# A change to a kernel

A Trainium2 kernel in Tile. Each change is traced through the code before it is run; then its result is given, and at the end why.

## The inputs

From the reference program:

~~~python
D_MODEL = 1024
BATCH = 1
SEQ = 256
DEPTH = 2
HEAD_DIM = 64
N_MIXERS = 2
DSW_GROUPS = ((128, 1), (512, 4), (2048, 16))
DSW_N_GROUPS = len(DSW_GROUPS)
DSW_HEADS_PER_GROUP = D_MODEL // (2 * HEAD_DIM)
DSW_HEADS = DSW_N_GROUPS * DSW_HEADS_PER_GROUP
DSW_OUT_WIDTH = DSW_HEADS_PER_GROUP * HEAD_DIM
MOBA_HEADS = D_MODEL // HEAD_DIM
MOBA_BLOCK = 256
MOBA_TOPK = 3
MOBA_Q_CHUNK = 32
D_FF = 4 * D_MODEL
REL_BUCKETS = 32
REL_MAX_DISTANCE = 2048
BIAS_HEADS = max(DSW_HEADS, MOBA_HEADS)
N_A_LAYERS = (DEPTH + 1) // 2
N_B_LAYERS = DEPTH // 2
EPS = 1e-6
NEG = -1e30
SCALE = HEAD_DIM ** -0.5
CTX_LEN = 256
GRID_W = 64
ROPE_THETA = 10000.0
QBLK = 128
A_HEADS = (D_MODEL // 2) // HEAD_DIM
A_KV_HEADS = A_HEADS // 4
A_WIDTH = A_HEADS * HEAD_DIM
B_WIDTH = D_MODEL - A_WIDTH
CONV_WIDTH = 31
AB_IN = A_WIDTH + 2 * A_KV_HEADS * HEAD_DIM + 2 * B_WIDTH
C_HEADS = (D_MODEL // 2) // HEAD_DIM
C_KV_HEADS = C_HEADS // 4
C_WIDTH = C_HEADS * HEAD_DIM
WINDOW = 128
def setup_inputs(seed=0):
    out = dict(first_inputs(seed))
    for name, value in second_inputs(seed + 1).items():
        if name != "x":
            out[name + "_2"] = value
    return out
def setup_inputs(seed=0):
    import zlib
    import numpy as np
    out = dict(_drawn_inputs(seed))
    spreads = {}
    factors = {'norm_mix': 4.647,
     'norm_ffn': 3.232,
     'a_q_gain': 8.0,
     'a_k_gain': 8.0,
     'b_q_gain': 8.0,
     'b_k_gain': 8.0,
     'ctx_2': 3.723,
     'mod_b_2': 2.802,
     'ln1_g_2': 8.0,
     'ln2_g_2': 5.759,
     'q_norm_a_2': 8.0,
     'k_norm_a_2': 8.0,
     'conv_b_2': 8.0,
     'conv_ln_g_2': 8.0,
     'conv_ln_b_2': 8.0,
     'q_norm_c_2': 8.0,
     'k_norm_c_2': 22.826,
     'sink_c_2': 8.0,
     'pool_scale_2': 8.0,
     'rt_grp_b_2': 8.0,
     'rt_exp_b_2': 8.0}
    for name, (base, spread) in spreads.items():
        noise = np.random.default_rng([zlib.crc32(name.encode()), seed]).standard_normal(out[name].shape)
        drawn = base * np.exp(spread * noise) if base else spread * noise
        out[name] = jnp.asarray(drawn.astype(out[name].dtype))
    for name, factor in factors.items():
        out[name] = (out[name] * factor).astype(out[name].dtype)
    return out
~~~

## The kernel

This version passes the check below. Parts that the changes do not touch are left out, as marked.

~~~python
import heapq
import math
from contextlib import ExitStack
import numpy as np
import concourse.bass as bass
import concourse.tile as tile
from concourse import mybir
F32 = mybir.dt.float32
F32R = mybir.dt.float32r
I32 = mybir.dt.int32
AF = mybir.ActivationFunctionType
OP = mybir.AluOpType
# ... lines 13 to 19 left out
NE = 32
RING = 5
SPLITS = 4
# ... lines 23 to 102 left out
def body(tc, d, dump=None):
    nc = tc.nc
    es = ExitStack()
    with es:
        const = es.enter_context(tc.tile_pool(name="const", bufs=1))
        small = es.enter_context(tc.tile_pool(name="small", bufs=4))
        dram = es.enter_context(tc.tile_pool(name="scratch", bufs=1, space=DRAM))
        pA = es.enter_context(tc.tile_pool(name="pA", bufs=6, space=PSUM))
        pT = es.enter_context(tc.tile_pool(name="pT", bufs=2, space=PSUM))
        ring = es.enter_context(tc.tile_pool(name="ring", bufs=RING))
        es.enter_context(tc.manual_schedule())
# ... lines 114 to 181 left out
        class Splits:
            def __init__(self, pool, first, last, n=SPLITS, skip=(), engine=nc.vector):
                self.pool, self.next, self.last, self.skip, self.engine = pool, first, last, skip, engine
                self.queue = []
                self.subs = []
                self.pos = 0
                self.hold = False
                self.held = 0
                for _ in range(n):
                    self.emit()
# ... lines 192 to 195 left out
            def emit(self):
                if self.hold:
# ... lines 198 to 219 left out
        def gemm(sp, xs, tiles, specs, psum_of, done, start=True, stop=True, late=False, free=True):
            j0 = sp.pos
            for i, t in enumerate(tiles):
                j = j0
                for c, n, ksubs in specs:
# ... lines 225 to 227 left out
                    for ks in ksubs:
# ... lines 229 to 236 left out
                        last_use = free and i == len(tiles) - 1
# ... lines 238 to 247 left out
        def gemm_all(sp, xs, tiles, n, ksubs, done):
            ps = [acc() for _ in tiles]
            view = lambda i: ps[i][:, :n]
            m, nk = 0, sum(len(ks) for ks in ksubs)
            for ks in ksubs:
                sub = sp.subs[sp.pos]
                sp.pos += 1
                for i, t in enumerate(tiles):
# ... lines 256 to 262 left out
            done([view(i) for i in range(len(tiles))])
        K8 = [[0, 1], [2, 3], [4, 5], [6, 7]]
        K4 = [[0, 1], [2, 3]]
        KP = [[4, 5], [6, 7], [0, 1], [2, 3]]
# ... lines 267 to 287 left out
        def table_of_roots():
            nc.scalar.activation(small.tile([128, 1], F32, name="sd"), epsc, AF.Sqrt)
# ... lines 290 to 294 left out
        class Normed:
            def __init__(self, l, parts=None, wk=None):
                self.l, self.parts, self.wk = l, parts, wk
                self.whole = None
                self.todo = {}
# ... lines 300 to 311 left out
            def start(self, src, t4, xn=None, later=None):
                for f in self.steps(src, t4, xn, False):
                    f()
                if later is not None:
                    defer(later, lambda: self.need(t4))
# ... lines 317 to 320 left out
            def finish(self, xn, t4):
                s, t = TILES[t4]
                ts = slice(t * 128, (t + 1) * 128)
                for k2 in range(2):
# ... lines 325 to 336 left out
                    if s in self.parts:
                        hi, lo = [h[:, 4 * k2:4 * k2 + 4, ts] for h in self.parts[s]]
                        nc.scalar.activation(hi, f, AF.Copy)
                        nc.gpsimd.tensor_tensor(lo, f, hi.bitcast(F32), op=OP.subtract)
            def __call__(self, k, t4):
                self.need(t4)
                s, t = TILES[t4]
                return [h[:, k, t * 128:(t + 1) * 128] for h in self.parts[s]]
        class Gained:
            def __init__(self, pool, gain):
                self.pool, self.gain = pool, gain
                self.hi = pool.tile([128, 8, 256], F32R, name="hi")
                self.lo = pool.tile([128, 8, 256], F32R, name="lo")
                self.ss, self.r, self.todo = {}, {}, {}
            def start(self, t, h, later):
# ... lines 352 to 355 left out
                defer(later, lambda: self.need(t, h))
# ... lines 357 to 396 left out
        class Mod:
            def __init__(self, pool, fring):
                self.pool, self.fring = pool, fring
                self.mb = []
                for j in range(2):
                    t = pool.tile([128, 512], F32, name=f"mb{j}")
                    nc.gpsimd.memset(t, 0.0)
                    self.mb.append(t)
                self.list = [(l, n) for l in range(2) for n in range(12)]
                self.i = 0
                self.todo = None
                self.load()
# ... lines 409 to 419 left out
            def step(self):
# ... lines 421 to 433 left out
                self.todo = lambda: self.rest(l, n, ms)
# ... lines 435 to 439 left out
            def rest(self, l, n, ms):
                q = trp()
                if n // 2 in KIND:
                    for j in range(4):
                        nc.tensor.matmul(q[:, 2 * j:2 * j + 2], ms[:, j * 128:(j + 1) * 128], selT, start=True, stop=True)
                    k0 = 4 * (n % 2)
                    nc.vector.tensor_copy(modT[:, l, KIND[n // 2], k0:k0 + 4, :],
                                          q[:, 0:8].rearrange("p (k s) -> p k s", s=2))
                    if n // 2 in (1, 4):
                        i, c0 = (0, C_LN1) if n // 2 == 1 else (1, C_LN2)
                        for s in range(2):
                            nc.vector.scalar_tensor_tensor(
                                scl[:, l, i, s, k0:k0 + 4], modT[:, l, 2 * i + 1, k0:k0 + 4, s], 1.0,
                                cols[:, c0 + 8 * l + k0:c0 + 8 * l + k0 + 4], op0=OP.add, op1=OP.mult)
                else:
                    nc.tensor.matmul(q[0:2, :], selT, ms, start=True, stop=True)
                    g = self.pool.tile([2, 512], F32, name="grow")
                    nc.scalar.activation(g, q[0:2, :], AF.Copy)
                    nc.gpsimd.dma_start(gd[l, (n // 2) // 3, :, (n % 2) * 512:(n % 2) * 512 + 512], g)
        def gate_load(wk, l, which, s, c=None):
            cs_ = slice(0, D) if c is None else slice(c * 512, (c + 1) * 512)
            g = wk.tile([128, cs_.stop - cs_.start], F32, name=f"gate{s}")
            nc.gpsimd.dma_start(g, gd[l, which, s:s + 1, cs_].to_broadcast([128, cs_.stop - cs_.start]))
            return g
# ... lines 464 to 479 left out
        class Bias:
            def __init__(self, wk, r0, n):
                self.args = wk, r0, n
                self.b = None
# ... lines 484 to 492 left out
        class Attention:
            def __init__(self, us):
                self.us = us
                self.a = self.i = self.v = 0
# ... lines 497 to 514 left out
                elif not last:
                    return False
                if last:
                    self.us[self.v].values()
                    self.v += 1
                return True
            def run(self, each):
                for i in range(len(self.us)):
                    each(i)
                    self.step()
                    tick()
                self.step()
        def turn_P(wk, P, n, width=768):
            PT = wk.tile([128, width], F32, name="PT", bufs=2)
            for i0 in range(0, n, 4):
                m = min(4, n - i0)
                p = trp()
                for i in range(m):
                    nc.tensor.transpose(p[:, i * 128:(i + 1) * 128], P[:, (i0 + i) * 128:(i0 + i + 1) * 128], ident)
                if i0 == 0:
                    nc.scalar.activation(PT[:, :m * 128], p[:, :m * 128], AF.Copy)
                else:
                    nc.vector.tensor_copy(PT[:, i0 * 128:(i0 + m) * 128], p[:, :m * 128])
            return PT
        class Output:
            def __init__(self, wk, parts, k0, t, later=2):
                self.O, self.den = None, small.tile([128, 8], F32, name="den", bufs=4)
                self.wk, self.parts, self.k0, self.t, self.left, self.later = wk, parts, k0, t, 8, later
                self.extra = self.todo = None
            def psum(self):
                if self.O is None:
                    self.O = acc()
                return self.O
            def ready(self):
                self.left -= 1
                if self.left:
                    return
                if self.extra:
# ... lines 553 to 559 stand in the diff
            def need(self):
                f, self.todo = self.todo, None
                if f:
                    f()
            def finish(self, o):
                p = trp()
                for i in range(4):
                    nc.tensor.transpose(p[:, i * 128:(i + 1) * 128], o[:, i * 128:(i + 1) * 128], ident)
                ts = slice(self.t * 128, (self.t + 1) * 128)
                hi, lo = [h[:, self.k0:self.k0 + 4, ts] for h in self.parts()]
                split_T(p.rearrange("p (k t) -> p k t", t=128), hi, lo)
        def rows_of(h):
            return slice(64 * (h % 2), 64 * (h % 2) + 64)
        class BiasUnit:
            def __init__(self, wk, t, rows_, QT, KT, V, bias, outs):
                self.__dict__.update(wk=wk, t=t, rows=rows_, QT=QT, KT=KT, V=V, bias=bias, outs=outs)
                self.nk = 128 * (t + 1)
            def ok(self):
                return True
            def logits(self):
                b = self.bias[0].fetch()[:, self.bias[1]]
                flat = [(r, g) for r, gs in enumerate(self.rows) for g in gs]
# ... lines 582 to 606 left out
            def exps(self):
                w = len(self.rows[0])
                for r in range(len(self.rows)):
                    s = self.S3[:, r * w:(r + 1) * w]
                    o, c = self.outs[r]
# ... lines 612 to 614 left out
            def values(self):
                nt = self.t + 1
                i = 0
                for r, gs in enumerate(self.rows):
                    o, c = self.outs[r]
# ... lines 620 to 625 left out
                for o, c in self.outs:
# ... lines 627 to 639 left out
        def attention_layer(name, sp, norm, G, Hg, bias0, gq, gk, mod, after):
            H = G * Hg
            cq = H // 8
            with ExitStack() as ph:
                wk = ph.enter_context(tc.tile_pool(name="wk" + name, bufs=1))
                QT = wk.tile([128, H // 2, 256], F32, name="QT")
                KT = wk.tile([128, H // 2, 256], F32, name="KT")
                V = wk.tile([128, 2, H * HD], F32, name="V")
# ... lines 648 to 650 left out
                bt = ph.enter_context(tc.tile_pool(name="bt" + name, bufs=2))
# ... lines 652 to 659 left out
                with tc.tile_pool(name="qk" + name, bufs=1) as qk:
# ... lines 661 to 668 left out
                at = ph.enter_context(tc.tile_pool(name="at" + name, bufs=1))
                oh = at.tile([128, Hg // 2, 256], F32R, name="oh")
                ol = at.tile([128, Hg // 2, 256], F32R, name="ol")
                outs = {(t, h0): Output(at, lambda: (oh, ol), h0 // 2, t) for t in range(2) for h0 in range(0, Hg, 8)}
                for q, bias in enumerate(biases):
                    for j in range(2):
# ... lines 675 to 677 left out
                        for t in (1, 0):
                            us.append(BiasUnit(at, t, rs, QT, KT, V, (bias, part_),
                                               [(outs[t, h // 8 * 8], h % 8) for h in hs]))
# ... lines 681 to 690 left out
                sp.hold = True
                gemm(sp, norm, (0, 1), [(len(order) - 1, 512, K8)], new_acc, last)
                sp.hold = False
                att.run(ahead)
                sp.resume()
                def part(k, t):
                    outs[t, k // 4 * 8].need()
# ... lines 698 to 704 left out
        def ffn(name, sp, norm, mod, after, between=None):
            with ExitStack() as ph:
                wk = ph.enter_context(tc.tile_pool(name="wkf" + name, bufs=1))
# ... lines 708 to 754 left out
        def rope_tables(wk, gain, q, tb=None):
# ... lines 756 to 777 left out
        def gqa_q(wk, ps, tab, QT, t4, later):
# ... lines 779 to 783 left out
            def norm():
# ... lines 785 to 791 left out
                turn_later(("q", t4), later, turn)
            defer(1, norm)
        def gqa_kv(wk, ps, tiles, tab, KT, V, j0, later):
            n = len(tiles)
# ... lines 796 to 805 left out
            def norm():
                r = end()
                for i, t4 in enumerate(tiles):
# ... lines 809 to 816 left out
                turn_later(("k", tiles[0]), later, turn)
            defer(1, norm)
        class GqaUnit:
            def __init__(self, wk, t4, hs, QT, KT, V, nkt, out, band=None, sink=None, low=None, keys=()):
                self.__dict__.update(wk=wk, t4=t4, hs=hs, QT=QT, KT=KT, V=V, nkt=nkt, out=out, band=band, sink=sink, low=low)
                self.needs = [("q", t4), *keys]
                self.t = TILES[t4][1]
# ... lines 824 to 859 left out
        class Spare:
            def __init__(self, **share):
                self.queue = {e: [] for e in share}
                self.share = share
                self.credit = {e: 0.0 for e in share}
# ... lines 865 to 875 left out
        def gated_out(sp, wk, parts, tiles, c, gates, after, ks=K8):
            def done(_, t4, ps):
                s, t = TILES[t4]
                g = wk.tile([128, 512], F32, name="gt", bufs=2)
                nc.vector.tensor_tensor(g, ps, gates[s], op=OP.mult)
                dst = streams[s][:, t, c * 512:(c + 1) * 512]
                (nc.vector if c else nc.gpsimd).tensor_tensor(dst, dst, g, op=OP.add)
                after(t4)
            gemm(sp, parts, tiles, [(c, 512, ks)], new_acc, done, late=c == 1)
# ... lines 885 to 890 left out
        class MixerAB:
            CHUNKS = {"gate": (1280, 512), "a": (768, 512), "kv": (512, 256), "q": (0, 512)}
            def __init__(self, es):
                self.es = es
                wk = self.wk = es.enter_context(tc.tile_pool(name="ab", bufs=1, side="right"))
                self.tq, self.tk = rope_tables(wk, R_QA, True), rope_tables(wk, R_KA, False)
                self.QT = {1: wk.tile([128, 4, 256], F32, name="QTc")}
                self.KT = wk.tile([128, 512], F32, name="KT")
                self.V = wk.tile([128, 4, 128], F32, name="V")
                self.y, self.GT, self.turned, self.halves = {}, {}, [0, 0], [0, 0]
                self.normable, self.normed = [], set()
                self.gone = set()
                self.parts_ = {}
                self.att = None
                self.spare = Spare(vector=0, gpsimd=0)
                on_tick.append(self.beside)
# ... lines 907 to 914 left out
            def parts(self, s):
# ... lines 916 to 919 left out
            def project(self, sp, norm, what, tiles, qk=None):
                n = self.CHUNKS[what][1]
                if what == "kv":
                    gemm_all(sp, norm, tiles, n, K8W,
                             lambda ps: gqa_kv(qk, ps, tiles, self.tk, self.KT, self.V, 0 if tiles[0] == 2 else 2, 5))
                else:
                    gemm(sp, norm, tiles, [(0, n, K8)], new_acc, lambda c, t4, ps: getattr(self, what)(t4, ps, qk))
            def plane(self, s, t):
                return self.y[s][:, 2 * t:2 * t + 2].rearrange("p k t -> p (k t)")
            def gate(self, t4, ps, _):
# ... lines 930 to 996 left out
            def lnorm_out(self, s, t, yt):
# ... lines 998 to 1004 left out
                hi, lo = self.parts(s)
# ... lines 1006 to 1008 left out
            def run(self, sp, norm, norms_done):
                order = (2, 3, 0, 1)
                at_es = ExitStack()
                at = at_es.enter_context(tc.tile_pool(name="atab", bufs=1))
                self.QT[0] = at.tile([128, 4, 256], F32, name="QT")
                us, outs = [], {}
                for t4 in order:
                    s, t = TILES[t4]
                    outs[t4] = Output(at, lambda s=s: self.parts(s), 0, t)
                    for hs in ([[h, h + 1] for h in range(0, 8, 2)] if s else [[h] for h in range(8)]):
                        us.append(GqaUnit(at, t4, hs, self.QT[s], self.KT, self.V, 2 if s else 4, outs[t4],
                                          keys=[("k", 2)] if s else [("k", 2), ("k", 0)]))
                self.att = Attention(us)
                for _ in range(FILL):
                    tick(2.0)
                self.project(sp, norm, "gate", (0, 1))
                norms_done()
                self.project(sp, norm, "a", (0, 1))
                with tc.tile_pool(name="qx", bufs=1, side="right") as qk:
                    self.project(sp, norm, "kv", (0, 1), qk)
                    sp.hold = True
                    self.project(sp, norm, "q", (0, 1), qk)
                    sp.hold = False
                    wait_for(lambda: ("q", 1) in there and not turns)
                sp.resume()
                gates = [gate_load(at, 0, 0, s, 0) for s in range(2)]
                def parts(k, t4):
                    s, t = TILES[t4]
                    if k < 4:
                        wait_for(lambda: not outs[t4].left)
                        outs[t4].need()
                    else:
                        wait_for(lambda: (s, t) in self.normed)
                    return [h[:, k, t * 128:(t + 1) * 128] for h in self.parts_[s]]
                gated_out(sp, at, parts, order, 0, gates, lambda t4: None)
                drain()
                on_tick.remove(self.beside)
                at_es.close()
                self.es.close()
                return parts
        class MixerCD:
            def __init__(self, hold, rings):
                self.hold, self.rings = hold, rings
                self.norm = Normed(1)
                self.first = []
            def tables(self):
                self.tq = rope_tables(self.hold, R_QC, True)
                self.tk = rope_tables(self.hold, R_KC, False, rope.rearrange("p t (a d) -> p t a d", a=2))
            def begin(self, combine):
                norm, tiles = self.norm, (0, 1, 2, 3)
# ... lines 1059 to 1061 left out
                norm.parts = {0: [self.rings[1].tile([128, 2048], F32, name="w").bitcast(F32R).rearrange("p (k t) -> p k t", k=8)
                                  for _ in range(2)]}
                st = {t4: norm.steps(streams[TILES[t4][0]][:, TILES[t4][1]], t4, xn[TILES[t4][0]][:, TILES[t4][1]]) for t4 in tiles}
# ... lines 1065 to 1067 left out
                    combine(t4, 0, nc.vector)
                    between()
                    combine(t4, 1, nc.vector)
                    square(t4)
                    root(t4)
                def one():
                    scale(0)
                    sp.emit()
                joined(0)
                joined(1, one)
                norm.need(0)
                sp.emit()
                scale(1)
                joined(2)
                sp.hold = True
                defer(2, lambda: norm.need(1))
                defer(3, lambda: scale(2))
                self.queries(0, lambda c, t, ps: self.first.append(ps))
                joined(3)
                sp.engine = nc.vector
                self.last = lambda: scale(3)
            def queries(self, t4, done):
# ... lines 1090 to 1101 stand in the diff
                    U = wk.tile([128, 2, 512], F32, name="U")
                    band = wk.tile([128, 2, 512], F32, name="band")
                    nc.gpsimd.memset(band[:, :, 0:256], 0.0)
# ... lines 1105 to 1111 stand in the diff
                        if not own:
                            own.extend(big(n, [128, 8, 256]) for n in ("lo0", "lo1"))
                        return own
                    for t4 in range(2):
                        o = outs[t4] = Output(at, out_parts, 0, t4)
                        low = small.tile([128, 8], F32, name="low", bufs=2)
                        def with_sink(o=o, low=low):
                            e = small.tile([128, 8], F32, name="es_")
                            nc.vector.tensor_tensor(e, low, sink, op=OP.add)
                            nc.scalar.activation(e, e, AF.Exp)
                            nc.vector.tensor_tensor(o.den, o.den, e, op=OP.add)
                        o.extra = with_sink
                        for h in range(8):
                            us.append(GqaUnit(at, t4, [h], QT, KT, V, 4, o, band[:, t4], sink, low, [("k", 0), ("k", 2)]))
                    att = Attention(us)
                    def keys(tiles, j0):
                        ps = []
                        w = units[end_moe[0] + 2]
                        for t4 in tiles:
                            norm.need(t4)
                            p = acc()[:, 0:256]
                            s, t = TILES[t4]
                            for k in range(8):
                                nc.tensor.matmul(p, norm.whole[s][:, k, t * 128:(t + 1) * 128], w[:, k], start=k == 0, stop=k == 7)
                                if k % 4 == 3:
                                    tick()
                            ps.append(p)
                        sp.hold = False
                        sp.resume(2)
                        if tiles[0] == 2:
                            consumed(end_moe[0] + 2)
                            sp.engine = nc.gpsimd
                        gqa_kv(at, ps, tiles, self.tk, KT, V, j0, 5)
                    chain = lambda c, t, ps: gqa_q(at, ps, self.tq, QT, t, 4)
# ... lines 1146 to 1159 left out
                    def pooled(g):
                        p = acc()
                        for tt in range(2):
                            nc.tensor.matmul(p[:, 0:256], U[:, tt, g * 128:(g + 1) * 128], pm[:, tt, g],
                                             start=tt == 0, stop=tt == 1)
                        ps_ = pl.tile([128, 256], F32, name="pp")
                        nc.scalar.activation(ps_, p[:, 0:256], AF.Copy)
                        def second():
                            hi, lo = out_parts()
                            p2 = acc()[:, 0:256]
                            nc.tensor.matmul(p2, pw[:, g], ps_, start=True, stop=True)
                            nc.scalar.activation(hi[:, 4 + g], p2, AF.Copy, scale=col(C_PS + g))
                            nc.vector.scalar_tensor_tensor(lo[:, 4 + g], p2, col(C_PS + g), hi[:, 4 + g].bitcast(F32),
                                                           op0=OP.mult, op1=OP.subtract)
                            left[0] -= 1
                        defer(1, second)
                    for g in range(4):
                        pooled(g)
                        tick(2.0)
                    def parts(k, t4):
                        if k < 4:
                            wait_for(lambda: not outs[t4].left)
                            outs[t4].need()
                        else:
# ... lines 1184 to 1193 stand in the diff
                NT = self.NT = len(order)
                rk = self.rk = right.enter_context(tc.tile_pool(name=f"rk{l}", bufs=1, side="right"))
                T = lambda shape, name, dt=F32: rk.tile([128, NT] + shape, dt, name=name)
                self.lg, self.em, self.o1, self.o2, self.c = T([36], "lg"), T([32], "em"), T([32], "o1"), T([32], "o2"), T([32], "c")
                self.f, self.gm, self.l1, self.l2 = T([1], "f"), T([1], "gm"), T([1], "l1"), T([1], "l2")
                self.M = T([32], "M", F32R)
                self.slot = hold.tile([128, NT, NE], F32, name=f"slot{l}")
                self.wt = hold.tile([128, NT, NE, 2], F32R, name=f"wt{l}")
                self.run = hold.tile([128, NE], F32, name=f"run{l}")
                self.before = hold.tile([128, NE], F32, name=f"before{l}")
                self.none = hold.tile([128, 1], F32, name=f"none{l}")
                nc.vector.memset(self.none, 0.0)
                self.over = hold.tile([128, 1], I32, name=f"over{l}")
# ... lines 1207 to 1212 stand in the diff
            def square(self, t4, c):
                if c == 0:
                    self.ss[t4] = small.tile([128, 2], F32, name="rss")
                q = self.rk.tile([128, 512], F32, name="sq")
                nc.scalar.activation(q, self.src(t4)[:, c * 512:(c + 1) * 512], AF.Square, accum_out=self.ss[t4][:, c:c + 1])
            def start(self, t4):
                self.square(t4, 1)
                s = small.tile([128, 1], F32, name="ss")
                nc.vector.tensor_tensor(s, self.ss[t4][:, 0:1], self.ss[t4][:, 1:2], op=OP.add)
                r = rstd_of(s, [128, 1], D)
                xn = self.rk.tile([128, D], F32, name="xn", bufs=2)
                nc.scalar.activation(xn[:, 0:512], self.src(t4)[:, 0:512], AF.Copy, scale=r)
                nc.vector.tensor_scalar(xn[:, 512:], self.src(t4)[:, 512:], r, None, op0=OP.mult)
                defer(6, lambda: self.turn(t4, xn))
            def turn(self, t4, xn):
                s, l = TILES[t4][0], self.l
                hT = self.rk.tile([128, 8, 128], F32, name="hT", bufs=2)
                for k2 in range(2):
                    p = trp().rearrange("p (k t) -> p k t", k=4)
                    for kk in range(4):
                        nc.tensor.transpose(p[:, kk], xn[:, (4 * k2 + kk) * 128:(4 * k2 + kk + 1) * 128], ident)
# ... lines 1234 to 1289 left out
            def weights(self):
                NT, T = self.NT, lambda shape, name: self.rk.tile([128, self.NT] + shape, F32, name=name)
# ... lines 1292 to 1306 left out
            def windows(self, wk):
# ... lines 1308 to 1317 left out
                for i, j in enumerate((1, 2, 4, 8, 16)):
                    r = self.run if j == 16 else wk.tile([128, NE], F32, name=f"run{i % 2}")
# ... lines 1320 to 1322 left out
                nc.vector.tensor_tensor(self.before, self.run, nw, op=OP.subtract)
                tot = wk.tile([128, 1], F32, name="tot")
                nc.vector.tensor_scalar(tot, self.run[:, NE - 1:NE], -float(EXTRA[self.l]), 0.0, op0=OP.add, op1=OP.max)
                nc.vector.tensor_copy(self.over, tot)
            def pick(self, wk, i):
                NT = self.NT
# ... lines 1329 to 1337 left out
                nc.vector.tensor_scalar(tmp, self.run, i, None, op0=OP.is_le)
# ... lines 1339 to 1355 left out
        def moe(l, route, u0, rings, during, ending, tail):
            NT, order = route.NT, route.order
            with ExitStack() as ph:
# ... lines 1359 to 1361 left out
                wk = ph.enter_context(tc.tile_pool(name=f"wkm{l}", bufs=1))
                class Side:
                    units = 12
                    def __init__(self, slots, w):
                        self.w = w
                        self.P = wk.tile([128, NT, 128], F32R, name="P", bufs=2)
                        nc.vector.tensor_tensor(self.P.rearrange("p t (a s) -> p t a s", a=2),
                                                b_(iota1[:, None, None, :], [128, NT, 2, 64]),
                                                b_(slots[:, :, :, None] if slots.shape[2] == 2 else slots[:, :, None, :],
                                                   [128, NT, 2, 64]), op=OP.is_equal)
                    def gather(self, h2):
# ... lines 1373 to 1376 left out
                        for i, t4 in enumerate(order):
                            hi, lo = route.tokens(t4, hs)
# ... lines 1379 to 1413 left out
                    def project(self, m, u):
                        p = acc()
                        for k0 in range(2):
                            v = u + 4 * m + 2 * k0
                            for k in range(4):
                                for a in range(2):
                                    nc.tensor.matmul(p[self.rows(a)], self.XT[:, 4 * k0 + k, self.rows(a)], units[v + a][:, k],
                                                     start=k0 + k == 0, stop=4 * k0 + k == 7)
# ... lines 1422 to 1455 left out
                    def combine(self, t4, halves=(0, 1), add=nc.gpsimd):
                        s, t = TILES[t4]
                        for n in halves:
# ... lines 1459 to 1462 left out
                            nc.vector.tensor_tensor(g, p, gates[s][:, c], op=OP.mult)
                            dst = streams[s][:, t, c]
                            add.tensor_tensor(dst, dst, g, op=OP.add)
                class Half(Side):
# ... lines 1467 to 1470 left out
                    def project(self, m, u):
                        p = acc()
                        for k0 in range(2):
                            for k in range(4):
                                self.columns(p, lambda a: self.XT[:, 4 * k0 + k, self.rows(a)], self.row(u, 2 * m + k0, k), 256,
                                             start=k0 + k == 0, stop=4 * k0 + k == 7)
                            self.used(u, 2 * m + k0)
# ... lines 1478 to 1505 left out
                def side(j):
                    if j == "extra":
                        return Half(*extra[0])
                    return Side(route.slot[:, :, 2 * j:2 * j + 2], route.wt[:, :, 2 * j:2 * j + 2])
# ... lines 1510 to 1513 left out
                cur, prev = side(0), None
                route.weights()
                cur.first_half()
                route.windows(wk)
                if EXTRA[l]:
                    ei, sl, w1 = route.pick(wk, route.none)
                    extra.append((sl, w1))
                    wanted[l] = ei
                route.right.close()
                wr = ph.enter_context(tc.tile_pool(name=f"wrm{l}", bufs=1, side="right"))
                gates = [gate_load(wr, l, 1, s) for s in range(NT // 2)]
                half = NT // 2
                u = u0
                for i, j in enumerate(jobs):
                    loop = jobs[i] == ("extra" if EXTRA[l] else OVER)
                    nxt = side(jobs[i + 1]) if i + 1 < len(jobs) and not loop else None
# ... lines 1530 to 1551 left out
                    if loop:
                        for t4 in order:
                            prev.combine(t4)
                        total = nc.values_load(route.over[0:1, 0:1], min_val=0, max_val=NT * 4)
                        with tc.If(total > 0, preferred_fallthrough_block=False), \
                                tc.tile_pool(name=f"ov{l}", bufs=1) as ok:
                            at = ok.tile([128, 1], F32, name="at")
                            nc.vector.memset(at, float(EXTRA[l]))
                            with tc.For_i(0, total):
                                ei, sl, w1 = route.pick(ok, at)
# ... lines 1562 to 1571 left out
                                nc.vector.tensor_scalar(at, at, 1.0, None, op0=OP.add)
                        prev, cur = None, side(jobs[i + 1])
# ... lines 1574 to 1615 left out
        def fetch_window(t, l, e, m, k0, nk):
            w = d[("ex_gate", "ex_up", "ex_down")[m]][l, bass.ds(e, 1), k0 * 128:(k0 + nk) * 128]
# ... lines 1618 to 1628 left out
        BETWEEN = {1: "gate", 2: "a", 3: "kv", 4: "q"}
# ... lines 1630 to 1652 left out
        def first_block(spool, nb, between, later):
            with ExitStack() as ph:
                es_mod = ph.enter_context(ExitStack())
                mp = es_mod.enter_context(tc.tile_pool(name="modp", bufs=1, side="right"))
                fring = es_mod.enter_context(tc.tile_pool(name="fring", bufs=2, side="right"))
# ... lines 1658 to 1671 left out
                sp = later["sp"] = Splits(spool, 0, end_ab)
                mod = Mod(mp, fring)
                def vectors():
                    with tc.tile_pool(name="bias", bufs=1) as bk:
# ... lines 1676 to 1681 left out
                for i in range(4):
                    nxt = []
                    def after(t, h):
                        if i == 3:
                            if h:
                                later["norm"].start(X[:, t], t, later=LATER[t])
# ... lines 1688 to 1704 left out
        def run():
            nonlocal streams, rope, rtw, tri_r, ones_r
            with ExitStack() as ph:
                nb = ph.enter_context(tc.tile_pool(name="nb", bufs=1))
                es_hold = ph.enter_context(ExitStack())
                es_sp = ph.enter_context(ExitStack())
                es_ab = ph.enter_context(ExitStack())
                es_wn = ph.enter_context(ExitStack())
                es_q = ph.enter_context(ExitStack())
                spool = es_sp.enter_context(tc.tile_pool(name="spab", bufs=SPLITS))
                pools["nb"] = nb
                later = {}
                def between(c):
                    nonlocal rope, rtw, tri_r, ones_r
                    sp = later["sp"]
                    if c == 0:
                        hold = pools["hold"] = es_hold.enter_context(tc.tile_pool(name="hold", bufs=1, side="right"))
                        C = later["C"] = hold.tile([128, 2, D], F32, name="C")
                        nc.gpsimd.dma_start(C, d["ctx"].rearrange("(t p) n -> p t n", p=128))
                        rope = hold.tile([128, 2, 128], F32, name="rope")
                        nc.gpsimd.dma_start(rope, d["rope"])
                        rtw = hold.tile([128, 2, 8, 36], F32, name="rtw")
                        nc.gpsimd.dma_start(rtw, d["rtw"].rearrange("l (k p) n -> p l k n", p=128))
                        both = hold.tile([128, 256], F32R, name="both")
                        nc.scalar.activation(both, cst[:, 128:384], AF.Copy)
                        tri_r, ones_r = both[:, 0:128], both[:, 128:256]
                        later["ab"] = MixerAB(es_ab)
                        wn = es_wn.enter_context(tc.tile_pool(name="wnc", bufs=1, side="right"))
                        norm = later["norm"] = Normed(0, {1: [big(f"{n}1", [128, 8, 256]) for n in ("hi", "lo")]}, wn)
                        for i, t4 in enumerate((2, 3)):
                            defer(8 + 8 * i, lambda t4=t4: norm.start(C[:, t4 - 2], t4, later=3))
                    if c in BETWEEN:
                        if c == 3:
                            later["qk"] = es_q.enter_context(tc.tile_pool(name="qc", bufs=1, side="right"))
                        later["ab"].project(sp, later["norm"], BETWEEN[c], (2, 3), later.get("qk"))
                        if c == 1:
                            es_wn.close()
                    if c == 6:
                        assert not any(k[0] in ("q", "k") for k in turns)
                        es_q.close()
                        later["norm"].wk = es_wn.enter_context(tc.tile_pool(name="wnx", bufs=1, side="right"))
                        later["norm"].parts[0] = [big(f"{n}0", [128, 8, 256]) for n in ("hi", "lo")]
                if first_block(spool, nb, between, later):
                    return
                hold, sp, norm = pools["hold"], later["sp"], later["norm"]
                streams = (X, later["C"])
                parts = later["ab"].run(sp, norm, es_wn.close)
                order = (2, 3, 0, 1)
                with ExitStack() as right:
                    with tc.tile_pool(name="gpab", bufs=1) as gp:
                        gates = [gate_load(gp, 0, 0, s, 1) for s in range(2)]
                        route = Route(0, order, hold, right)
                        gated_out(sp, gp, parts, order, 1, gates, route.start)
                    es_sp.close()
                    if see(5):
                        drain()
                        return
                    es_ring = ExitStack()
                    with es_ring:
                        rings = {es_ring.enter_context(tc.tile_pool(name=f"ring{n}", bufs=n)): n for n in RING2[0]}
                        cd = MixerCD(hold, list(rings))
                        moe(0, route, end_ab, rings, cd.tables, table_of_roots, cd.begin)
# ... lines 1767 to 1780 stand in the diff
                def store(combine):
                    for t4 in range(2):
                        combine(t4, 0, nc.gpsimd)
                        combine(t4, 1, nc.vector)
                        nc.sync.dma_start(d["out"][t4 * 128:(t4 + 1) * 128], X[:, t4])
                with tc.tile_pool(name="ringm", bufs=RING2[1]) as ring2:
                    moe(1, route, end_cd, {ring2: RING2[1]}, lambda: None, lambda: None, store)
        rope = rtw = tri_r = ones_r = None
        pools = {}
        def big(name, shape):
            n, s = name[:2], name[2]
            return pools["hold"].tile(shape, F32R, name=name) if s == "1" else pools["nb"].tile(shape, F32R, name=n)
        run()
def kernel(**inputs):
    import concourse.bacc as _bacc
    from concourse.bass_utils import run_bass_kernel_spmd as _run
    nc = _bacc.Bacc("TRN2", target_bir_lowering=False, num_devices=1)
    arrays = {f"in_{k}_dram": v for k, v in _prep(inputs).items()}
    d = {k[3:-5]: nc.dram_tensor(k, v.shape, mybir.dt.from_np(v.dtype), kind="ExternalInput").ap()
         for k, v in arrays.items()}
    d["out"] = nc.dram_tensor("out_0_dram", (256, D), F32, kind="ExternalOutput").ap()
# ... lines 1802 to 1805 left out
~~~

## The check

Each version is built for the chip and then run in the instruction-level simulator with its race detector on. The run must end, and the outputs must be finite and agree with the reference within bounds. A version can fail by a data race, a semaphore race, a deadlock, NaN or inf, wrong values, a read of memory that it has not written, or a refusal by the build. The simulator fills memory that was never written with NaN and refuses most reads of bytes that still belong to an earlier tile. Tile gives a tile its slot at its first write; tiles of one tag take their slots in the order in which the code first writes them, while other ready work may be reordered; a deadlock over slots is found when the kernel is built.

## Change 1, to the kernel above

~~~diff
--- before.py
+++ after.py
@@ -553,7 +553,7 @@
                     self.extra()
                 rd = small.tile([128, 8], F32, name="rd")
                 nc.vector.reciprocal(rd, self.den)
-                o = self.wk.tile([128, 512], F32, name="o", bufs=2)
+                o = self.wk.tile([128, 512], F32, name="o")
                 nc.vector.tensor_tensor(heads(o), heads(self.O), b_(rd[:, :, None], [128, 8, HD]), op=OP.mult)
                 self.todo = lambda: self.finish(o)
                 defer(self.later, self.need)
@@ -1090,12 +1090,12 @@
                 gemm(self.sp, self.norm, (t4,), [(0, 512, K8)], new_acc, done, free=t4 == 1)
                 if t4 == 0:
                     self.sp.pos -= 4
-            def run(self, rest):
+            def run(self, right):
                 norm, sp = self.norm, self.sp
                 with ExitStack() as inner:
                     wk = inner.enter_context(tc.tile_pool(name="wkcd", bufs=1))
                     at = inner.enter_context(tc.tile_pool(name="atcd", bufs=1))
-                    pl = inner.enter_context(tc.tile_pool(name="plcd", bufs=1, side="right"))
+                    pl = right.enter_context(tc.tile_pool(name="plcd", bufs=1, side="right"))
                     QT = wk.tile([128, 4, 256], F32, name="QT")
                     KT = wk.tile([128, 512], F32, name="KT")
                     V = wk.tile([128, 4, 128], F32, name="V")
@@ -1105,7 +1105,7 @@
                     nc.gpsimd.dma_start(band[:, :, 256:512], d["band"])
                     pw = pl.tile([128, 4, 128], F32, name="pw")
                     nc.gpsimd.dma_start(pw, d["pool_w"].rearrange("g c d -> c g d"))
-                    gates = [gate_load(pl, 1, 0, 0, 0)]
+                    gate = gate_load(pl, 1, 0, 0)
                     sink = rows[:, R_SINK:R_SINK + 8]
                     us, outs, own = [], {}, []
                     def out_parts():
@@ -1184,10 +1184,12 @@
                             wait_for(lambda: not left[0])
                         ts = slice(t4 * 128, (t4 + 1) * 128)
                         return own[0][:, k, ts], own[1][:, k, ts]
-                    gated_out(sp, pl, parts, (0, 1), 0, gates, lambda t4: None, KP)
+                    gated_out(sp, pl, parts, (0, 1), 0, [gate[:, :512]], lambda t4: None, KP)
                     drain()
                     on_tick.remove(beside)
-                return rest(sp, parts, (0, 1))
+                route = Route(1, (0, 1), self.hold, right)
+                gated_out(sp, pl, parts, (0, 1), 1, [gate[:, 512:]], route.start, KP)
+                return route
         class Route:
             def __init__(self, l, order, hold, right):
                 self.l, self.order, self.hold, self.right = l, order, hold, right
@@ -1207,6 +1209,7 @@
                 self.H, self.ss, self.placed = {}, {}, []
                 for t4 in order:
                     self.square(t4, 0)
+                table_of_roots()
             def src(self, t4):
                 s, t = TILES[t4]
                 return streams[s][:, t]
@@ -1767,14 +1770,7 @@
                         if see(6):
                             drain()
                             return
-                        right = ph.enter_context(ExitStack())
-                        def rest(sp, parts, tiles):
-                            with tc.tile_pool(name="gpcd", bufs=1) as gp:
-                                gates = [gate_load(gp, 1, 0, 0, 1)]
-                                route = Route(1, tiles, hold, right)
-                                gated_out(sp, gp, parts, tiles, 1, gates, route.start, KP)
-                            return route
-                        route = cd.run(rest)
+                        route = cd.run(ph.enter_context(ExitStack()))
                 if see(7):
                     drain()
                     return
~~~

### Trace

1. The hunks, in order.
- Hunk 1, `Output.ready`: tile `o` [128, 512] F32 loses `bufs=2` and takes the count of its pool `self.wk`.
- Hunk 2, `MixerCD.run`: the parameter `rest` becomes `right`; pool `plcd` (right side) is entered on `right` instead of `inner`.
- Hunk 3: `gate_load(pl, 1, 0, 0)` loads a [128, D] tile of tag `gate0` in place of the [128, 512] half.
- Hunk 4: the first `gated_out` takes `gate[:, :512]`; `Route(1, ...)` and the second `gated_out` move into `run`, with pool `pl` and `gate[:, 512:]`; pool `gpcd` goes.
- Hunk 5: `Route.__init__` ends with `table_of_roots()`, a ScalarE Sqrt into a `small` tile of tag `sd`.
- Hunk 6: the caller drops `rest` and passes `ph.enter_context(ExitStack())`.

2. Slots of `o`. The three creators are `Output(at, ...)` with `at` from `"at" + name`, `"atab"` and `"atcd"`, each `bufs=1`. Tag `o` therefore has one slot in each pool. The writer is `nc.vector.tensor_tensor(heads(o), heads(self.O), ...)`. The readers are the four `nc.tensor.transpose(..., o[:, i * 128:(i + 1) * 128], ident)` in `finish`, which are traced only when `need` runs, through `defer(self.later, self.need)` with `later=2` or through a direct `outs[...].need()`. The body runs under `tc.manual_schedule()`, so trace order carries weight. The question: can a second `o` be written in one pool before the first one's transposes are traced, and does that close a cycle?

3. `MixerAB`. Units are listed per tile in `order = (2, 3, 0, 1)`. Tiles 2 and 3 have four units of two heads, tiles 0 and 1 eight units of one head. `left` starts at 8 and `ready` writes `o` at 0. Unit indices 0-3 finish `outs[2]`, 4-7 `outs[3]`, 8-15 `outs[0]`, 16-23 `outs[1]`. `step` runs one `values()` per call (`self.v += 1`), so consecutive `o` writes lie at least four steps apart, while the deferral is 2. How often `beside` steps within one tick is in lines left out. At one step a tick, `finish` of `outs[2]` is traced two ticks before `o` of `outs[3]` is written.

4. `MixerCD`. `for t4 in range(2)` with `for h in range(8)` gives units 0-7 to `outs[0]` and 8-15 to `outs[1]`: eight steps between the two writes, against a deferral of 2.

5. `attention_layer`. `outs` is keyed by `(t, h0)` for `h0 in range(0, Hg, 8)`. With Hg = 8 (first layer) there are two outputs, with Hg = 16 four. Units are appended as `for q, bias`, `for j in range(2)`, `for t in (1, 0)`, so t alternates from unit to unit. Each unit carries `[(outs[t, h // 8 * 8], h % 8) for h in hs]`, and `values` ends in `for o, c in self.outs`. For Hg = 8, the last two units are (last q, j = 1, t = 1) and (last q, j = 1, t = 0). The first brings `outs[1, 0].left` to 0 and the second brings `outs[0, 0].left` to 0. The two `o` writes come in consecutive `values()` calls.

6. The ticks between them. `Attention.run` does `each(i)`, `self.step()`, `tick()` per unit and one more `self.step()` after the loop. With n units, the t = 1 output becomes ready in some step and the t = 0 output in the next, one `tick()` later. If the trailing `self.step()` handles the last unit, the sequence is step, tick, step. A deferral of 2 has then not expired unless `each(i)` or `values()` tick as well. Those bodies, `defer` and `tick` are left out. On the printed lines, the trace order is: write `o` (t = 1), write `o` (t = 0), and only then the transposes of either. Two slots covered that overlap; one slot does not.

7. Does the overlap close a cycle? The second write needs the slot, which frees after the four transposes of the first `o` on TensorE. Those transposes need the first write (earlier on VectorE), `ident`, and a `trp()` tile from `pT` with `bufs=2`. The Trainium skill, "PSUM — Partial Sum Buffer", states that the VectorE queue is strict FIFO and that matmuls start and complete in program order. A cycle needs an instruction ahead of the transposes on TensorE, or a `trp()` slot, to depend on the blocked write or on VectorE work traced after it. After the last step come `sp.resume()`, whose emits use `engine=nc.vector`, then `part`, whose first call is `outs[t, k // 4 * 8].need()`. If t = 1 is asked first, or the deferral fires first, its transposes follow only the last unit's value matmuls and the chain resolves. If t = 0 is asked first, `finish` of t = 0 is traced before `finish` of t = 1; the gemm tile lists printed elsewhere are `(0, 1)`. TensorE then holds transposes of the second `o`, which wait for its write, which waits for the slot, which waits for transposes behind them. That is a closed cycle under a kept trace order.

8. The Hg = 16 layer. Here `outs[1, 0]` and `outs[0, 0]` finish in neighbouring units in the middle of the list, if heads are taken in ascending order. Depending on lines left out, later units' work may then be traced between the blocked write and the deferred transposes: logits, `turn_P` with its `trp()` tiles, and value matmuls. Any of these matmuls that needs a VectorE result traced after the second write gives the same cycle. The window is one tick, and its contents are partly left out.

9. Pools. `plcd` now outlives `inner`. `Route` enters `rk1` on the same `right` afterwards, and `route.right.close()` in `moe` closes `rk1`, then `plcd`, before `wrm1` opens: last opened, first closed. `wkcd` and `atcd` close earlier without the `side="right"` argument. `parts` returns `own`, made by `big` in `nb` (suffix "0"), which survives.

10. The gate. `c is None` gives `slice(0, D)`, read from `gd[1, 0, 0:1, :]`. `Mod.rest` writes `gd[l, (n // 2) // 3, ...]`; n = 4 and 5 give index 0, halves 0 and 512, both in `first_block`. `gated_out` reads `gates[s]` with s = 0, shape [128, 512], matching `ps`. Growth is 2 KiB a partition in `plcd`, while `gpcd` with its gate and `gt` slots goes and `atcd` shrinks by 2 KiB; the total cannot be formed. `gt` keeps `bufs=2` and is consumed inside `done`.

11. `table_of_roots`. It reads `epsc`, a constant, and writes a fresh `sd` tile in `small` (4 slots) that has no reader. It follows the Square activations and only moves a table load; no value changes.

12. Weighing. Hunks 2 to 6 close on printed lines. The fault is the single slot of `o` in `attention_layer`, where `for t in (1, 0)` makes two outputs ready one tick apart while the release is deferred by two. The cycle depends on the order of `need` calls and on work inside the window, partly unseen, so it is probable and not certain. A slot cycle is found at build, ahead of any value fault. The forecast is a deadlock.

Verdict before the run: it deadlocks (chance of passing: 36 in 100).

### Result

The version deadlocked.

~~~text
DeadlockException: Deadlock detected!
Tile o_1750 (needed by I-1751, InstTensorTensor from kernel.py::557) is waiting for a slot of tag 'o' (without tag= or offset=, a tile's tag is its name) of pool 'ata' (bufs=1); all of that tag's slots are held by o_1743.
Tile w_1814 (needed by I-1815, InstDMACopy from kernel.py::176) is waiting for a slot of tag 'w' (without tag= or offset=, a tile's tag is its name) of pool 'ring' (bufs=5); all of that tag's slots are held by w_1067, w_1115, w_1135, w_1420, w_1621.
If the tiles on a line above must be live at the same time, raise bufs= for their tag or give some of them another tag.
  line 1798, in kernel: with tile.TileContext(nc) as tc:
~~~

## Trying a fix

Steps 5 to 7 found it. `o_1750` is the second write at `kernel.py::557`; pool `ata` comes from `"at" + name`, and `o_1743` holds its one slot. Tile `w_1814` waits likewise for tag `w` in `ring`, likely behind that block. `attention_layer` needs two slots.

~~~diff
--- before.py
+++ after.py
@@ -554,5 +554,5 @@
                 rd = small.tile([128, 8], F32, name="rd")
                 nc.vector.reciprocal(rd, self.den)
-                o = self.wk.tile([128, 512], F32, name="o")
+                o = self.wk.tile([128, 512], F32, name="o", bufs=1 if self.extra else 2)
                 nc.vector.tensor_tensor(heads(o), heads(self.O), b_(rd[:, :, None], [128, 8, HD]), op=OP.mult)
                 self.todo = lambda: self.finish(o)
~~~

Only the outputs of `MixerCD` set `extra`, so `ata` and `atab` get two slots back, as in the passing version, and the second `o` waits for nothing traced behind it. `atcd` keeps one: its two writes lie eight units apart, and its saved 2 KiB pays for the whole gate in `plcd`. Remaining risks are several steps in one tick of `beside`, and the space of `plcd` beside `rk1`, whose total cannot be formed. Both look moderate to small. Chance of passing: 80 in 100.

The patched version passed the check.

The run confirms two slots in `ata` and `atab` and one in `atcd`; it was not run on a chip. The patch cures the fault: each overlapping `o` in `attention_layer` has its own slot. It gives up the saved slot in `atab` and in every pool of `attention_layer`, `ata` among them; whether `atab` needs its second is not shown. That `MixerCD` alone sets `extra` holds for printed lines, and blaming tag `w` on the block guesses at left-out ones.

## Why change 1 failed

The rule comes from the message: tiles of one tag that are live together need as many slots as there are tiles. The instruction that closes the cycle is not named. Before the change, `bufs=2` on `o` protected these lines in every pool that an `Output` writes to.

On a chip. The build stops while the instructions are being ordered, so no program exists and nothing reaches a chip.

The trace in hindsight. Steps 5 and 6 decided it. Step 9 is false in one point: `own` is made from the names "lo0" and "lo1", and `big` puts a name ending in "1" in `hold`, so only the first tile lies in `nb`. Both pools outlive `inner`, so the step's conclusion stands. Step 7 is false in one point too: the tile lists of the `gemm` calls printed elsewhere are not all `(0, 1)`; `(2, 3)`, `(t4,)` and `order = (2, 3, 0, 1)` are printed as well.

The first result settles that the overlap blocks the build. It does not name the cycle, so step 7's order of `need` calls, inferred from other tile lists, stays likely.

The patched version bears out step 4, with one slot in `atcd`, and the conclusions of steps 9 to 11. One slot in `atab` (step 3) and in the Hg = 16 layer (step 8) is not shown to work or to fail; the patched version has two slots there. Steps 3, 6, 7 and 8 rested on left-out lines, among them `beside`, `defer`, `tick` and parts of `values`.

To carry over. When `bufs` of a tile is lowered in a helper that several callers share, check for each caller how many steps separate two writes of that tag and how long the last reader of the first tile is deferred. A gap shorter than the deferral can leave two tiles live at once, unless the first one's last reader is called earlier by another path, and one slot can then deadlock the build, as it did here.
